# A change to a kernel

A Trainium2 kernel in raw Bass. Each change is traced through the code before it is run; then its result is given, and at the end why.

## The inputs

From the reference program:

~~~python
D_MODEL = 1024
BATCH = 1
SEQ = 256
DEPTH = 2
N_A_LAYERS = DEPTH // 2
N_B_LAYERS = DEPTH - N_A_LAYERS
LRU_WIDTH = 1280
LRU_BLOCK = 256
LRU_HEADS = LRU_WIDTH // LRU_BLOCK
CONV_WIDTH = 4
LRU_C = 8.0
N_HEADS = 8
N_KV_HEADS = 4
HEAD_DIM = 128
KV_GROUP = N_HEADS // N_KV_HEADS
MOBA_BLOCK = 256
MOBA_TOPK = 3
Q_CHUNK = 16
REL_BUCKETS = 32
REL_MAX_DIST = 128
D_FF = -(-8 * D_MODEL // (3 * 256)) * 256
RMS_EPS = 1e-6
NEG_INF = -1e30
N_META = 16
CHUNK = 128
PAD = CHUNK - N_META
EPS = 1e-6
CONV_A_WIDTH = D_MODEL
CONV_A_K = 3
SSD_HEAD_DIM = 64
SSD_HEADS = D_MODEL // SSD_HEAD_DIM
SSD_INNER = SSD_HEADS * SSD_HEAD_DIM
SSD_GROUPS = 4
SSD_STATE = 128
SSD_CONV_K = 4
SSD_CONV_DIM = SSD_INNER + 2 * SSD_GROUPS * SSD_STATE
RET_HEADS = 4
RET_QK_DIM = 256
RET_V_DIM = D_MODEL // RET_HEADS
RET_WIDTH = RET_HEADS * RET_V_DIM
ROPE_BASE = 10000.0
SB_HEADS = 8
SB_HEAD_DIM = D_MODEL // SB_HEADS
SB_WIDTH = SB_HEADS * SB_HEAD_DIM
N_BRANCH = 4
BRANCH_WIDTH = D_MODEL
def setup_inputs(seed=0):
    out = dict(first_inputs(seed))
    for name, value in second_inputs(seed + 1).items():
        if name != "x":
            out[name + "_2"] = value
    return out
def setup_inputs(seed=0):
    import zlib
    import numpy as np
    out = dict(_drawn_inputs(seed))
    spreads = {}
    factors = {'norm_mix': 4.208,
     'norm_ffn': 3.295,
     'lru_b_gates': 8.0,
     'kv_mod_b': 3.901,
     'kv_norm': 8.0,
     'ssd_conv_b_2': 2.855,
     'ssd_norm_2': 3.995,
     'norm_ffn_post_2': 3.164}
    for name, (base, spread) in spreads.items():
        noise = np.random.default_rng([zlib.crc32(name.encode()), seed]).standard_normal(out[name].shape)
        drawn = base * np.exp(spread * noise) if base else spread * noise
        out[name] = __import__('jax').numpy.asarray(drawn.astype(out[name].dtype))
    for name, factor in factors.items():
        out[name] = (out[name] * factor).astype(out[name].dtype)
    return out
~~~

## The kernel

This version passes the check below. Parts that the changes do not touch are left out, as marked.

~~~python
from collections import namedtuple
from contextlib import ExitStack
import numpy as np
import concourse.bass as bass
from concourse import mybir
F32 = mybir.dt.float32
F32R = mybir.dt.float32r
ALU = mybir.AluOpType
ACT = mybir.ActivationFunctionType
AX = mybir.AxisListType
P = 128
D = 1024
SEQ = 256
META = 16
TOK = META + SEQ
# ... lines 16 to 18 left out
FF = 2816
FT = FF // P
EPS = 1e-6
BANKS = 4
NS = 8
HI_AHEAD = 6
LO_AHEAD = 5
KB = 8
KEYS = ((0, 128), (128, 128), (256, 16))
SEG = ((0, 0, 272), (272, 128, 144), (416, 256, 16))
PACK = 432
MOD_SECTIONS = 14
MOD_TILES = MOD_SECTIONS * DT8
MOD_FIRST = 2 * DT8
# ... lines 33 to 38 left out
for _name, _w in PARAMS:
    PCOL[_name] = _n
    _n += _w
PCOLS = _n
CONSTS = [("ident", 128), ("suffix", 128), ("incl", PACK), ("strict", PACK), ("decay", 4 * PACK),
          ("cos", TOK), ("sin", TOK)]
CCOL, _n = {}, 0
for _name, _w in CONSTS:
    CCOL[_name] = _n
    _n += _w
CCOLS = _n
BIASW = 384
# ... lines 51 to 60 stand in the diff
        self.count = {s: self.units for s in SIGNALS.get(kind, ())}
        if raw and kind in ("act", "vtok"):
            self.count["gated"] = raw
        if raw and kind == "glu":
            self.count["gated"] = self.count["joined"] = raw // 2
    def order(self):
        if self.kind in ("merge", "merge_split"):
            return [(t, 0) for t in (0, 2, 4, 6, 1, 3, 5, 7)] + \
                [(4 * i + j, 0) for i in range(2, self.n // 4) for j in (0, 2, 1, 3)]
        if len(self.parts) > 1:
            return [(4 * i + j, q) for i in range(self.n // 4) for q in range(len(self.parts)) for j in range(4)]
        return [(t, 0) for t in range(self.n)]
    def groups(self):
        if self.kind in ("merge", "merge_split"):
            return [[x] for x in self.seq[:4]] + [self.seq[4:6], self.seq[6:8]] + [[x] for x in self.seq[8:]]
        return [self.seq[:self.lead]] + [[x] for x in self.seq[self.lead:]]
SHIFT = {"mix0": 0, "ffn0": 24, "kv": 48, "mix1": 64, "ffn1": 88}
RAW_AT = {4: (0, 1), 5: (2, 3), 6: (4,), 7: (5, 6)}
SIGNALS = {"conv_split": ("mixed", "high", "low"), "conv_silu": ("mixed", "high"), "vtok": ("turned", "copied"),
           "glu": ("high", "low"), "conv_gate": ("high", "low"), "merge_split": ("mixed", "high", "low"),
           "rotate": ("mixed",)}
def plan():
    seq = dict(off=META, T=SEQ)
    ph = [Phase("lru_x", "conv_split", 10, lead=4, mods=8, **seq), Phase("lru_gates", "gates", 10, "XC", (4,), mods=6, **seq),
# ... lines 85 to 97 stand in the diff
               Phase(f"up_a{l}", "merge", 16, "HY", l=l, **tail),
               Phase(f"dt{l}", "dt", 1, l=l), Phase(f"s_x{l}", "conv_silu", 8, l=l),
               Phase(f"s_bc{l}", "conv_silu", 8, l=l, t0=8), Phase(f"s_z{l}", "act", 8, l=l),
               Phase(f"r_q{l}", "rotate", 8, l=l), Phase(f"r_k{l}", "rotate", 8, l=l),
               Phase(f"up_b{l}", "merge", 16, "HB", l=l, **tail),
               Phase(f"r_v{l}", "vtok", 8, l=l), Phase(f"r_g{l}", "act", 8, l=l),
               Phase(f"up_c{l}", "merge", 16, "HY", l=l, **tail),
               Phase(f"b_v{l}", "vtok", 8, l=l), Phase(f"b_kq{l}", "act", 16, l=l),
               Phase(f"up_d{l}", "merge_split", 16, "HY", l=l, **tail),
               Phase(f"mix_out{l}", "act", 8, "M", l=l, norm=f"post{l}", lead=4, **tail),
               Phase(f"ffn_up{2 + l}", "glu", 44, l=l, lead=4, raw=44, raw_of=f"fpre{l}", raw_rhs="H", **tail),
               Phase(f"ffn_down{2 + l}", "act", 8, "F", (8, 8, 6), l=l, norm=f"fpost{l}", **tail)]
    count = {s: 0 for s in ("mixed", "high", "low", "turned", "copied", "gated", "joined")}
    used, first, g = [0] * BANKS, 0, 0
    for p in ph:
# ... lines 113 to 116 left out
        tiles = list(dict.fromkeys(t for t, _ in p.order()))
        p.bank, p.use = [0] * p.n, [0] * p.n
        for i, t in enumerate(tiles):
            p.bank[t] = b = (first + i) % BANKS
# ... lines 121 to 123 left out
        first = (first + p.n + p.n % 2) % BANKS
        p.seq = []
        for t, q in p.order():
            p.seq.append(Chunk(g, t, q, sum(p.parts[:q]), p.parts[q], q == len(p.parts) - 1, g % NS, g // NS))
            g += 1
        m = len(p.seq)
        if p.kind == "resid":
            m = [x.g for x in p.seq if x.t == 4][-1] - p.seq[0].g
        p.mods_at = [(i + 1) * p.mods // m - i * p.mods // m if i < m else 0 for i in range(len(p.seq))]
    at = MOD_FIRST
    for p in ph:
        p.mod_tiles = []
        for n in p.mods_at:
            p.mod_tiles.append(list(range(at, at + n)))
            at += n
    assert at == MOD_TILES, at
    return ph
class Own:
# ... lines 142 to 146 left out
    def wait(self, ins=None, back=0):
        if ins is not None:
            self.mark(ins)
        self.eng.wait_ge(self.sem, self.n - back)
def flat(buf, t, off, n):
    if len(buf.shape) == 2:
        pitch = 384 if buf.shape[1] == 8 * 384 else TOK
        at = t * pitch + off
        return buf[:, at:at + n]
    return buf[:, t, off:off + n]
def col(buf, c):
    return buf[:, c:c + 1]
def two_layer_pair(nc, a, out):
# ... lines 160 to 162 left out
    with ctx:
        base = nc.sbuf_base + 31 & ~31
        top = [base]
        def place(name, shape, dt=F32, at=None):
            size = int(np.prod(shape[1:])) * 4
            if at is None:
                at = top[0]
                top[0] = at + (size + 31 & ~31)
            assert at + size <= nc.sbuf_usable_end, (name, at + size - nc.sbuf_usable_end)
            return nc.alloc_sbuf_tensor_at(name, shape, dt, offset=at)
        raw_at = top[0]
        raw = place("raw", [P, NS, KB * P])
        w_lo = place("w_lo", [P, NS, KB * P], F32R, at=raw_at)
        w_hi = place("w_hi", [P, NS, KB * P], F32R)
# ... lines 177 to 182 left out
        BT = place("bias_t", [P, 8, SEQ], at=m_at)
        M2 = place("lru_m2", [P, LT - 2, SEQ], at=m_at)
        OH = place("onehot", [32, BIASW], at=m_at)
        RB = place("rel_bias", [32, 8], at=m_at + 4 * BIASW)
        BR = place("bias_row", [8, BIASW], at=m_at + 8 * BIASW)
        CI = place("conv_in", [P, BANKS, TOK + 4])
        CO = place("conv_out", [P, BANKS, TOK])
        ACS = place("acs", [16, TOK])
        RSTD = place("rstd", [P, TOK])
        PV = place("params", [P, PCOLS])
        CS = place("consts", [P, CCOLS])
        ONES = place("ones", [P, P])
        MOD = place("mod", [P, MOD_TILES])
        MACC = place("mod_acc", [P, MOD_TILES])
        SM = place("small", [P, 224])
        region = top[0]
# ... lines 199 to 204 stand in the diff
        META8, SUM2 = tiles("meta_scaled", [P, DT8, META], 46), tiles("sum2", [P, TOK], 47)
        MW8 = place("mod_raw_first", [P, MOD_FIRST, D], at=region)
        MW = tiles("mod_raw", [P, MOD_RING, D], 50)
        CBC = place("silu_c", [P, D], at=region + (50 * TOK * 4 + 31 & ~31) + MOD_RING * D * 4)
        XCh, XCl = tiles("xc_hi", [P, LT, TOK], 0, F32R), tiles("xc_lo", [P, LT, TOK], LT, F32R)
        YB, XC = tiles("y_branch", [P, LT, SEQ], 20), tiles("xc", [P, LT, SEQ], 30)
        LA = tiles("lru_a", [P, LT, SEQ], 40)
        Yh, Yl = tiles("y_hi", [P, DT8, TOK], 0, F32R), tiles("y_lo", [P, DT8, TOK], 8, F32R)
        AK, AQ = tiles("a_k", [P, 4, SEQ], 16), tiles("a_q", [P, 8, SEQ], 20)
        AV = tiles("a_v", [P, 2, 512], 28)
        AL, APT = tiles("a_logits", [P, 2, 384], 32), tiles("a_probs_t", [P, 2, 384], 35)
        U = tiles("u", [P, DT8, TOK + 2], 16)
        XS, BC, Z = tiles("s_xs", [P, 8, TOK], 16), tiles("s_bc", [P, 8 * TOK], 24), tiles("s_z", [P, 8, TOK], 32)
        XT = tiles("s_xdt", [P, 3, D], 40)
        CB = tiles("s_cb", [P, 4, PACK], 0)
        SE = tiles("s_decay", [P, 3, PACK], 6.4)
        SQ, SR = tiles("s_squares", [P, 2, TOK], 11.3), tiles("s_roots", [P, 2, TOK], 13.4)
        YBh, YBl = tiles("yb_hi", [P, DT8, TOK], 16, F32R), tiles("yb_lo", [P, DT8, TOK], 32, F32R)
        AB = tiles("acs_rows", [P, 8, TOK], 24)
        SD = tiles("s_dt", [16, 7, TOK], 6.4)
        RSQ, RRT = tiles("r_squares", [P, 8, TOK], 43.2), tiles("r_roots", [P, 4, TOK], 39.2)
        RQ, RK = tiles("r_q", [P, 8 * TOK], 51.3), tiles("r_k", [P, 8 * TOK + P - 16], 59.3)
        RV, RG, RP = tiles("r_v", [P, 3, D], 16), tiles("r_g", [P, 8, TOK], 28), tiles("r_p", [P, 2, PACK], 36)
        BK, BV, BQ = tiles("b_k", [P, 8 * 384], 16), tiles("b_v", [P, 3, D], 28), tiles("b_q", [P, 8 * TOK], 40)
        ZS, SA, SS, SW = (tiles(n, [P, 2, PACK], 48 + 4 * i) for i, n in enumerate(("b_z", "b_a", "b_s", "b_w")))
        Mh, Ml = tiles("m_hi", [P, DT8, TOK], 16, F32R), tiles("m_lo", [P, DT8, TOK], 24, F32R)
        bank = [ctx.enter_context(nc.psum_tensor(f"stream{i}", [P, 512], F32)) for i in range(BANKS)]
        B = [ctx.enter_context(nc.psum_tensor(f"side{i}", [P, 512], F32)) for i in range(4)]
        def sem(name):
            return ctx.enter_context(nc.semaphore(name))
# ... lines 235 to 259 left out
        stat_no = {n: i for i, n in enumerate(["mix0", "ffn0", "kv", "ffn1", "pre0", "post0", "fpre0", "fpost0", "pre1",
                                               "post1", "fpre1", "fpost1"])}
        raw_first, at = {}, 0
        for n in ("ffn0", "kv", "ffn1", "pre0", "fpre0", "pre1", "fpre1"):
            raw_first[n] = at + (n in SHIFT or n == "pre0")
            at = raw_first[n] + DT8
# ... lines 266 to 287 left out
        def make_low(eng, g):
# ... lines 289 to 292 left out
            eng.tensor_tensor(w_lo[:, x.slot, 0:x.kb * P], raw[:, x.slot, 0:x.kb * P],
                              w_hi[:, x.slot, 0:x.kb * P].bitcast(F32), ALU.subtract).then_inc(lo_ready, 1)
        block = ctx.enter_context(nc.Block())
        @block.sync
        def _(sp):
# ... lines 298 to 304 left out
            def load(p, x):
# ... lines 306 to 308 left out
                sp.dma_start(raw[:, x.slot, 0:x.kb * P], src[:, x.at * P:(x.at + x.kb) * P])\
                    .then_inc(raw_ready[x.slot], 16)
            sp.dma_start(CBC[:, :], a["c"].to_broadcast([P, D])).then_inc(loaded["c"], 16)
            sp.dma_start(PV[:, :], a["params"]).then_inc(loaded["params"], 16)
            sp.dma_start(MOD[:, :], a["mod_b"]).then_inc(loaded["mod_b"], 16)
# ... lines 314 to 323 left out
            for p, x in chunks_all[4:]:
# ... lines 325 to 329 left out
                if p.name.startswith("s_bc") and x is p.seq[4]:
# ... lines 331 to 334 left out
                if p.name.startswith("r_q") and x is p.seq[7]:
                    sp.wait_ge(side["cb_done"], 4 * (p.l + 1))
                    sp.dma_start(AB[:, :, :], acs_rows[p.l][8:16].unsqueeze(0).to_broadcast([P, 8, TOK])).then_inc(side["acs_high"], 16)
                if p.name == "lru_x" and x is p.seq[-1]:
                    sp.wait_ge(side["bias_row"], 1)
                    sp.dma_start(bias_rows, BR[:, :].unsqueeze(1).to_broadcast([8, P, BIASW])).then_inc(side["bias_out"], 16)
                if p.name == "ffn_up0" and x is p.seq[12]:
# ... lines 342 to 353 left out
        def _(pool):
            own = Own(pool, pool_own)
            def add_up(sem_, first, src, total, off, n, done):
                for k in range(1, DT8):
                    pool.wait_ge(sem_, first + k + 1)
                    before = src[:, 0, off:off + n] if k == 1 else total[:, 0:n]
                    ins = pool.tensor_tensor(total[:, 0:n], before, src[:, k, off:off + n], ALU.add)
                    if k < DT8 - 1:
                        own.wait(ins)
                    else:
                        ins.then_inc(done, 1)
            for p in ph:
                if p.name == "ffn_down1":
                    pool.wait_ge(squares2, 1)
                    add_up(squares2, 1, M, SUM2, 0, TOK, squares2_added)
                if p.name.startswith("mix_out"):
                    add_up(squares, 8 * stat_no[f"fpre{p.l}"], S8, SUM1, p.off, p.T, squares_added)
                if p.name == "ffn_down2":
                    add_up(squares, 8 * stat_no["pre1"], S8, SUM1, 0, TOK, squares_added)
        @block.tensor
        def _(pe):
            def three(ps, x, wcol, rhs, k, off, n, first, last):
                W = slice(wcol * P, (wcol + 1) * P)
# ... lines 377 to 382 stand in the diff
                pe.wait_ge(bank_free[s], p.use[t])
                if t % 2 == 0:
                    pe.wait_ge(sig["low"], by["lru_x"].base["low"] + t + 2)
                for g in range(2):
                    for k in range(2):
                        last = three(bank[s][:, g * SEQ:(g + 1) * SEQ], x, 2 * g + k, rhs_of["XC"],
                                     2 * (t // 2) + k, 0, SEQ, k == 0, k == 1)
                last.then_inc(chunk_done, 1)
            def group(p, xs, ready, seen, beside=None):
                for x in xs:
                    pe.wait_ge(lo_ready, x.g + 1)
                    if x.part == 0:
                        pe.wait_ge(bank_free[p.bank[x.t]], p.use[x.t])
                off = 0 if p.rhs == "XC" else p.off
                merge = p.kind in ("merge", "merge_split")
                for k in range(max(x.kb for x in xs)):
                    if beside is not None and k in beside:
                        beside[k]()
                    for x in xs:
                        if k >= x.kb:
                            continue
                        raw = x.t < p.raw
                        if raw:
                            if k + 1 > seen[1]:
                                seen[1] = k + 1
                                pe.wait_ge(raw_lo, raw_first[p.raw_of] + k + 1)
                        elif ready is not None and (not merge or x.t % 2) and x.at + k + 1 > seen[0]:
                            seen[0] = x.at + k + 1
# ... lines 411 to 418 stand in the diff
                s = p.bank[t]
                b = B[t % 2]
                if p.raw:
                    pe.wait_ge(sig["gated"], p.base["gated"] + t + 1)
                else:
                    pe.wait_ge(bank_free[s], p.use[t] + 1)
                pe.wait_ge(sig["copied"], p.base["copied"] + t + 1)
                keys = KEYS if p.T == TOK else KEYS[:2]
                for i, (q, n) in enumerate(keys):
                    last = pe.transpose(b[0:n, i * P:(i + 1) * P], CO[:, s, q:q + n], ident)
                last.then_inc(sig["turned"], 1)
            def sum_up(name, n):
                pe.wait_ge(squares_added, stat_no[name])
                last = pe.matmul(B[0][:, 0:n], ONES[:, :], SUM1[:, 0:n], start=True, stop=True)
                if name == "pre0":
                    last = pe.matmul(B[1][:, 0:TOK], ONES[:, :], SUM2[:, 0:TOK], start=True, stop=True)
                last.then_inc(sum_done, 1)
            def attention():
# ... lines 437 to 442 left out
                def turn_probs(h):
# ... lines 444 to 446 left out
                    for i in range(3):
                        last = pe.transpose(B[2][:, i * P:(i + 1) * P], AL[:, h % 2, i * P:(i + 1) * P], ident)
                    last.then_inc(side["att_t"], 1)
                def values(h):
# ... lines 451 to 453 left out
                    v = slice(h // 2 * P, (h // 2 + 1) * P)
# ... lines 455 to 457 left out
                def head(i):
                    if 2 <= i <= 9:
                        turn_probs(i - 2)
                    if i < 8:
                        pe.wait_ge(bank_free[by["q"].bank[i]], by["q"].use[i] + 1)
# ... lines 463 to 468 left out
            def packed_scores(b, key, kt, q, qt, tiles=1, pitch=TOK):
                for n, (c, q0, w) in enumerate(SEG):
                    for i in range(tiles):
                        at = pitch * (kt + i) + n * P
                        last = pe.matmul(b[:, c:c + w], key[:, at:at + P], q[:, TOK * (qt + i) + q0:TOK * (qt + i) + q0 + w],
                                         start=i == 0, stop=i == tiles - 1)
                return last
            def weighted(b, v, vcols, w):
                for n, (c, q0, m) in enumerate(SEG):
                    last = pe.matmul(b[:, q0:q0 + m], v[:, n, vcols], w[:, c:c + m], start=n == 0, stop=n == 2)
                return last
            def state_space(l):
                def turn_steps():
                    pe.wait_ge(side["dt_acs"], l + 1)
                    for i in range(2):
                        for n, (q, w) in enumerate(KEYS):
                            src = SD[0:16, 6, q:q + w] if i == 0 else ACS[0:16, q:q + w]
                            last = pe.transpose(B[0][0:w, 48 * i + 16 * n:48 * i + 16 * n + 16], src, CS[0:16, 0:16])
                    last.then_inc(side["dt_turned"], 1)
                def turn_x(m):
# ... lines 489 to 495 left out
                    for j in range(4):
                        last = pe.transpose(B[1 + m % 3][0:w, j * P:(j + 1) * P], XS[:, 4 * half + j, q:q + w], ident)
                    last.then_inc(side["x_turned"], 1)
# ... lines 499 to 512 left out
                def outputs(h):
# ... lines 514 to 516 left out
                    weighted(B[h % 3], XT, slice(h // 2 * P, h // 2 * P + P), SE[:, h % 3]).then_inc(side["head_y"], 1)
# ... lines 518 to 532 left out
            def retention(l):
# ... lines 534 to 540 left out
                def outputs(h):
                    pe.wait_ge(side["v_centered"], 4 * l + h + 1)
                    pe.wait_ge(side["ret_p"], 4 * l + h + 1)
                    for e in range(2):
# ... lines 545 to 547 left out
                        weighted(B[2 + e], RV, slice(t * P, (t + 1) * P), RP[:, h % 2]).then_inc(side["ret_y"], 1)
# ... lines 549 to 563 left out
            def stick_breaking(l):
                p = by[f"b_kq{l}"]
                pe.wait_ge(sig["copied"], by[f"b_v{l}"].end["copied"] + 2)
                def scores(h):
                    for t in (2 * h, 2 * h + 1):
                        pe.wait_ge(bank_free[p.bank[t]], p.use[t] + 1)
# ... lines 570 to 585 left out
                def outputs(h):
# ... lines 587 to 589 left out
                    weighted(B[3], BV, slice(h * P, (h + 1) * P), SW[:, h % 2]).then_inc(side["sb_o"], 1)
# ... lines 591 to 599 left out
            def run(name, ready=None, beside=None, inside=None):
                p = by[name]
                seen = [0, 0]
                for i, xs in enumerate(p.groups()):
                    if p.kind == "gates":
                        gates(p, xs[0])
                    else:
                        first = i == 0 and p.raw and p.kind != "vtok"
# ... lines 608 to 627 left out
            for k in range(DT8):
                pe.wait_ge(squares, k + 1)
                last = pe.matmul(B[0][:, 0:SEQ], ONES[:, :], S8[:, k, META:], start=k == 0, stop=k == DT8 - 1)
            last.then_inc(sum_done, 1)
# ... lines 632 to 663 left out
        def _(act):
            own = Own(act, act_own)
            table_set = [None]
            def make_high(g):
# ... lines 668 to 670 left out
                act.wait_ge(raw_ready[x.slot], 16 * (x.gen + 1))
                act.copy(w_hi[:, x.slot, 0:x.kb * P], raw[:, x.slot, 0:x.kb * P]).then_inc(hi_ready, 1)
# ... lines 673 to 684 left out
            def tile(p, x):
# ... lines 686 to 692 left out
                if p.kind in ("conv_split", "conv_silu"):
                    act.wait_ge(chunk_done, done)
                    act.copy(CI[:, s, 3:3 + p.T], bank[s][:, 0:p.T]).then_inc(bank_free[s], 1)
                    if p.kind == "conv_silu":
                        act.wait_ge(bank_free[s], free)
                        act.wait_ge(sig["high"], p.base["high"] + t - 3)
                        act.activation(CO[:, s, 0:p.T], CI[:, s, 0:p.T], ACT.Identity,
                                       bias=col(PV, PCOL["ssd_conv_b"] + 16 * p.l + p.t0 + t),
                                       scale=col(PV, PCOL["ssd_conv_w"] + 64 * p.l + p.t0 + t)).then_inc(tapped, 1)
# ... lines 702 to 712 left out
                elif p.kind == "vtok":
# ... lines 714 to 717 left out
                    act.copy(CO[:, s, 0:p.T], bank[s][:, 0:p.T]).then_inc(bank_free[s], 1)
# ... lines 719 to 722 left out
                elif p.kind == "act":
# ... lines 724 to 730 left out
                    if p.norm:
                        act.activation(flat(S8, t, off, p.T), bank[s][:, 0:p.T], ACT.Square).then_inc(squares, 1)
# ... lines 733 to 739 left out
                if p.kind == "glu" and t < p.raw:
# ... lines 741 to 745 left out
                    else:
                        cut()
                        act.wait_ge(sig["joined"], p.base["joined"] + t // 2 + 1)
                        act.copy(flat(Fh, t // 2, p.off, p.T), CO[:, s - 1, 0:p.T]).then_inc(sig["high"], 1)
# ... lines 750 to 752 left out
                if p.kind in ("glu", "merge", "merge_split") and t % 2 == 0:
                    func = {"glu": ACT.Silu}.get(p.kind, ACT.Sigmoid)
                    act.wait_ge(chunk_done, done)
                    if merge and t >= 8:
                        act.wait_ge(bank_free[p.bank[t - 7]], p.use[t - 7] + 1)
                    if p.name.startswith("up_a") and t == 0:
                        act.wait_ge(sig["low"], by[f"a_b{p.l}"].end["low"])
                    act.activation(CI[:, c, 3:3 + p.T], bank[s][:, 0:p.T], func).then_inc(bank_free[s], 1)
                if p.kind in ("glu", "merge", "merge_split") and t % 2:
# ... lines 762 to 764 left out
                    if p.kind == "glu":
                        act.copy(flat(Fh, q, p.off, p.T), CO[:, c, 0:p.T]).then_inc(sig["high"], 1)
# ... lines 767 to 796 left out
                if p.kind == "resid":
# ... lines 798 to 804 left out
                    if p.norm == "pre0":
                        act.activation(M[:, t, META:], X[:, t, META:], ACT.Square,
                                       scale=col(PV, PCOL["final_norm"] + t)).then_inc(squares2, 1)
                    return
                cut()
            def raw_meta():
                act.wait_ge(scale_ready, scale_no["pre0"] + 1)
# ... lines 812 to 842 left out
            def inverse_root(src, dst, scale, ready, no, done):
                act.wait_ge(ready, no)
                own.wait(act.activation(dst, src, ACT.Ln, bias=SM[:, EPSC:EPSC + 1], scale=scale))
# ... lines 846 to 849 left out
            def root_twice():
                log_exp()
                act.wait_ge(sum_done, stat_no["pre0"] + 1)
                act.activation(RSTD[:, 0:META], B[1][:, 0:META], ACT.Ln, bias=SM[:, EPSC:EPSC + 1], scale=1.0 / D)
                own.wait(act.activation(RSTD[:, META:], B[1][:, META:TOK], ACT.Ln, bias=SM[:, EPSQ:EPSQ + 1], scale=1.0 / D))
                act.activation(RSTD[:, :], RSTD[:, :], ACT.Exp, scale=-0.5).then_inc(rstd_ready, 1)
                inverse_root(B[0][:, 0:SEQ], R1[:, :], 1.0 / D, sum_done, stat_no["pre0"] + 1, root1_ready)
            def high_h(name, k, off, n, dst):
# ... lines 858 to 860 left out
                else:
                    act.activation(dst[:, k, off:off + n], S8[:, k, off:off + n], ACT.Identity,
                                   bias=MOD[:, SHIFT[name] + k:SHIFT[name] + k + 1]).then_inc(h_hi, 1)
# ... lines 864 to 868 left out
            def softplus(z, u, ln, w, no):
                log_exp()
                if no > 1:
                    d = by[f"dt{no - 2}"]
                    act.wait_ge(bank_free[d.bank[0]], d.use[0] + 1)
                own.wait(act.activation(u, z, ACT.Abs))
# ... lines 875 to 886 left out
            def input_factor(t):
                act.wait_ge(side["gate_m2"], t + 1)
                m = M2[:, t, :] if t < 8 else CO[:, t - 8, 0:SEQ]
                own.wait(act.activation(m, m, ACT.Ln, bias=SM[:, EPSC + 1:EPSC + 2]))
# ... lines 891 to 917 left out
            def state_space(l):
                def head(i):
                    if i < 16:
# ... lines 921 to 931 left out
                        own.wait(ins)
# ... lines 933 to 967 left out
            def stick_breaking(l):
                log_exp()
                def soft(h):
# ... lines 971 to 977 left out
                    own.wait(act.activation(SA[:, b, :], SA[:, b, :], ACT.Exp, scale=-1.0))
# ... lines 979 to 1068 left out
        def _(dve):
            own = Own(dve, vec_own)
            tt, ts, stt = dve.tensor_tensor, dve.tensor_scalar, dve.scalar_tensor_tensor
            def low(dst, src, high):
                return tt(dst, src, high.bitcast(F32), ALU.subtract)
            def mod_tile(m):
# ... lines 1075 to 1082 left out
                stt(w, w, 1.0, CBC[:, :], ALU.mult, ALU.mult, accum_out=MACC[:, m:m + 1]).then_inc(mod_done, 1)
                if m % DT8 == DT8 - 1 and m >= MOD_FIRST:
                    mod_section(m // DT8, 1)
            def mod_section(j, n):
                dve.wait_ge(mod_done, DT8 * (j + n))
                c = slice(DT8 * j, DT8 * (j + n))
                own.wait(tt(MOD[:, c], MACC[:, c], MOD[:, c], ALU.add))
            resid_gate = {"lru_out": 16, "ffn_down0": 40, "attn_out": 80, "ffn_down1": 104}
# ... lines 1091 to 1093 left out
            def tile(p, x, mods):
                t, s = x.t, p.bank[x.t]
                done, T = x.g + 1, p.T
                def cut():
                    make_low(dve, x.g + LO_AHEAD)
                    for m in mods:
                        mod_tile(m)
                if not x.final:
                    cut()
                    return
                if t < p.raw:
                    out_of_root(p, x)
                if p.kind in ("conv_split", "conv_silu"):
                    at = t + p.t0
# ... lines 1108 to 1110 left out
                    if p.kind == "conv_split":
                        own.wait(ts(CO[:, s, 0:T], CI[:, s, 0:T], col(PV, w0 + at), col(PV, b0 + at), ALU.mult, ALU.add))
                    else:
                        dve.wait_ge(tapped, 16 * p.l + p.t0 + t + 1)
                    for j in range(1, 4):
                        dst = flat(XC, t, 0, T) if p.kind == "conv_split" and j == 3 else CO[:, s, 0:T]
                        ins = stt(dst, CI[:, s, j:j + T], col(PV, w0 + names[2] * j + at), CO[:, s, 0:T],
                                  ALU.mult, ALU.add)
                        if j < 3:
                            own.wait(ins)
# ... lines 1121 to 1125 left out
                        if t == p.n - 1:
                            low_conv(p, t)
                    return
                if p.kind == "vtok":
                    cut()
                    if t:
                        take_values(p, t - 1)
                    if t == p.n - 1:
                        take_values(p, t)
                    return
                if p.kind == "resid":
                    for k in RAW_AT.get(t, ()):
# ... lines 1138 to 1143 stand in the diff
                c4 = q % BANKS if p.kind in ("merge", "merge_split") else p.bank[t - t % 2]
                if p.kind in ("glu", "merge", "merge_split") and t % 2 and t >= p.raw:
                    dve.wait_ge(chunk_done, done)
                    dve.wait_ge(bank_free[p.bank[t - 1]], p.use[t - 1] + 1)
                    f = CI[:, c4, 3:3 + T]
                    if p.name in ("up_a0", "up_a1"):
                        dst = flat(M, q, p.off, T)
                    else:
                        dst = CO[:, c4, 0:T]
                    tt(dst, f, bank[s][:, 0:T], ALU.mult).then_inc(bank_free[s], 1)
                    if p.kind in ("merge", "merge_split") and not p.name.startswith("up_a"):
                        dve.wait_ge(bank_free[s], p.use[t] + 1)
                        m = flat(M, q, p.off, T)
                        if p.kind == "merge":
                            tt(m, m, dst, ALU.add).then_inc(merged, 1)
                        else:
                            tt(dst, m, dst, ALU.add).then_inc(sig["mixed"], 1)
                if p.kind == "conv_gate":
                    w0 = PCOL["conv_a"] + 24 * p.l
                    own.wait(ts(CO[:, s, 0:T], flat(U, t, 0, T), col(PV, w0 + t), None, ALU.mult))
                    for j in (1, 2):
                        own.wait(stt(CO[:, s, 0:T], flat(U, t, j, T), col(PV, w0 + 8 * j + t), CO[:, s, 0:T],
                                     ALU.mult, ALU.add))
                    dve.wait_ge(chunk_done, done)
                    tt(CI[:, s, 3:3 + T], CO[:, s, 0:T], bank[s][:, 0:T], ALU.mult).then_inc(bank_free[s], 1)
# ... lines 1169 to 1172 left out
                if p.kind == "rotate" and t % 2:
                    e = s - 1
                    dve.wait_ge(chunk_done, done)
                    p1, p2 = bank[e][:, 0:T], bank[s][:, 0:T]
# ... lines 1177 to 1184 left out
                    tt(flat(dst, 2 * q + 1, 0, T), t3, t4, ALU.add).then_inc(sig["mixed"], 1)
# ... lines 1186 to 1188 left out
                if p.norm and t == p.n - 1:
                    if p.kind == "resid":
                        raw_low(p.norm, t, META, SEQ)
# ... lines 1192 to 1196 left out
                if p.norm and t > 1:
# ... lines 1198 to 1202 left out
            def add_squares(p, t):
                dve.wait_ge(squares, 8 * stat_no[p.norm] + t + 1)
# ... lines 1205 to 1207 left out
                if t < DT8 - 1:
                    own.wait(ins)
                elif p.norm != "pre0":
                    ins.then_inc(squares_added, 1)
                else:
                    own.wait(ins)
                    dve.wait_ge(squares2_added, 1)
                    stt(SUM2[:, META:], total, EPS, SUM2[:, META:], ALU.mult, ALU.add).then_inc(squares_added, 1)
            def raw_meta():
# ... lines 1217 to 1221 left out
                dve.wait_ge(raw_hi, raw_first["pre0"])
# ... lines 1223 to 1236 left out
            def out_of_root(p, x):
                t, s, T = x.t, p.bank[x.t], p.T
                if t == 0:
                    dve.wait_ge(rstd_ready, stat_no[p.raw_of] + 1)
                dve.wait_ge(chunk_done, x.g + 1)
                ps, root = bank[s][:, p.lead_in:p.lead_in + T], RSTD[:, 0:T]
# ... lines 1243 to 1248 left out
                tt(dst, ps, root, ALU.mult).then_inc(bank_free[s], 1)
                if p.kind in ("glu", "cx") and t % 2:
# ... lines 1251 to 1256 left out
                    if p.lead_in:
                        stt(CO[:, s - 1, 0:T], dst, SM[:, c:c + 1], f, ALU.add, ALU.mult).then_inc(sig["joined"], 1)
                    else:
                        tt(CO[:, s - 1, 0:T], dst, f, ALU.mult).then_inc(sig["joined"], 1)
            def take_values(p, t):
# ... lines 1262 to 1268 left out
                if V is RV and t % 2:
# ... lines 1270 to 1272 left out
                    own.wait(dve.tensor_reduce(m, v, AX.X, ALU.add))
# ... lines 1274 to 1288 left out
            def low_h(name, k, off, n, hi, lo):
                dve.wait_ge(h_hi, 8 * split_no[name] + k + 1)
                if name in SHIFT:
                    c = SHIFT[name] + k
                    stt(lo[:, k, off:off + n], S8[:, k, off:off + n], MOD[:, c:c + 1], hi[:, k, off:off + n].bitcast(F32),
                        ALU.add, ALU.subtract).then_inc(h_lo, 1)
                else:
                    low(lo[:, k, 0:off + n], S8[:, k, 0:off + n], hi[:, k, 0:off + n]).then_inc(h_lo, 1)
            def mod_scale(name, g):
                c = SHIFT[name] + 8
                own.wait(stt(SM[:, GS:GS + 8], MOD[:, c:c + 8], 1.0, PV[:, g:g + 8], ALU.add, ALU.mult))
            def new_x(name, raw, off, n):
                dve.wait_ge(rstd_ready, stat_no[name] + 1)
                for k in range(DT8 + 2):
                    if k < DT8:
                        own.mark(tt(S8[:, k, off:off + n], M[:, k, off:off + n], RSTD[:, 0:n], ALU.mult))
                    if 1 <= k <= DT8:
                        own.wait(back=1 if k < DT8 else 0)
                        xk = X[:, k - 1, off:off + n]
                        tt(xk, xk, S8[:, k - 1, off:off + n], ALU.add).then_inc(x_new, 1)
# ... lines 1309 to 1313 left out
            def softplus(z, u, ln, w, d, tmp, dst, no):
                dve.wait_ge(sp_u, no)
                ts(w, u, 1.0, None, ALU.add).then_inc(sp_w, 1)
                dve.wait_ge(sp_w, no)
                own.wait(ts(d, w, -1.0, None, ALU.add))
                own.wait(ts(tmp, d, 1e-30, None, ALU.max))
                own.wait(dve.reciprocal(tmp, tmp))
                own.wait(tt(tmp, tmp, u, ALU.mult))
                dve.wait_ge(sp_ln, no)
                own.wait(tt(tmp, tmp, ln, ALU.mult))
                own.wait(stt(d, d, 0.0, u, ALU.is_equal, ALU.mult))
                own.wait(tt(tmp, tmp, d, ALU.add))
                own.wait(stt(dst, z, 0.0, tmp, ALU.max, ALU.add))
            def recurrence_beside(name):
                def decay(t):
# ... lines 1329 to 1331 left out
                    own.wait(tt(a2, LA[:, t, :], LA[:, t, :], ALU.mult))
                    stt(m, a2, 1.0, m, ALU.add, ALU.mult).then_inc(side["gate_m2"], 1)
# ... lines 1334 to 1344 left out
            def scan(t):
                dve.wait_ge(side["gate_sqrt"], t + 1)
                m = M2[:, t, :] if t < 8 else CO[:, t - 8, 0:SEQ]
                own.wait(tt(XC[:, t, :], XC[:, t, :], m, ALU.mult))
                own.wait(dve.tensor_tensor_scan(XC[:, t, :], LA[:, t, :], XC[:, t, :], 0.0, ALU.mult, ALU.add))
# ... lines 1350 to 1352 left out
            def attention():
                dve.wait_ge(loaded["bias"], 16)
                def logits(h):
# ... lines 1356 to 1360 left out
                    own.wait(stt(AL[:, b, P:], B[b][:, P:384], P ** -0.5, BT[:, h, :], ALU.mult, ALU.add))
                    m = SM[:, AMX + 2 * b:AMX + 2 * b + 2]
                    dve.tensor_reduce(m[:, 0:1], AL[:, b, 0:P], AX.X, ALU.max)
                    own.wait(dve.tensor_reduce(m[:, 1:2], AL[:, b, P:], AX.X, ALU.max))
                    ts(m, m, -1.0, None, ALU.mult).then_inc(side["att_max"], 1)
                def probs(h):
# ... lines 1367 to 1369 left out
                    own.wait(dve.reciprocal(sm, sm))
# ... lines 1371 to 1384 left out
            def step_sizes(l):
                softplus(SD[:, 0, :], SD[:, 1, :], SD[:, 2, :], SD[:, 3, :], SD[:, 4, :], SD[:, 5, :], SD[:, 6, :], 2 + l)
                own.wait(ts(SD[:, 5, :], SD[:, 6, :], SM[0:16, EA + l:EA + l + 1], -1.0, ALU.mult, ALU.mult))
                dve.tensor_tensor_scan(ACS[:, :], ONES[0:16, 0:1].to_broadcast([16, TOK]), SD[:, 5, :], 0.0,
                                       ALU.mult, ALU.add).then_inc(side["dt_acs"], 1)
            def state_space(l):
# ... lines 1391 to 1433 left out
                def add_group(g):
                    dve.wait_ge(side["y_squared"], 4 * l + g + 1)
                    tt(SQ[:, 0, :], SQ[:, 0, :], SQ[:, 1, :], ALU.add).then_inc(side["y_sq"], 1)
# ... lines 1437 to 1464 left out
            def retention(l):
# ... lines 1466 to 1472 left out
                def gate(h):
                    dve.wait_ge(side["ret_copy"], 8 * l + 2 * h + 2)
                    tt(RSQ[:, 2 * h, :], RSQ[:, 2 * h, :], RSQ[:, 2 * h + 1, :], ALU.add).then_inc(side["y_sq"], 1)
                    for t in (2 * h, 2 * h + 1):
                        dve.wait_ge(bank_free[p.bank[t]], p.use[t] + 1)
# ... lines 1478 to 1486 left out
                own.wait()
# ... lines 1488 to 1494 left out
            def stick_breaking(l):
                def head(i):
                    n8 = 8 * l + i
                    if i < 8:
# ... lines 1499 to 1502 left out
                        own.wait(stt(SS[:, b, :], ZS[:, b, :], 0.0, SA[:, b, :], ALU.max, ALU.add))
                        tt(SS[:, b, :], SS[:, b, :], strict, ALU.mult).then_inc(side["sb_sp"], 1)
                    if 1 <= i <= 8:
# ... lines 1506 to 1509 left out
                        own.wait(tt(SW[:, b, :], ZS[:, b, :], B[2][:, 0:PACK], ALU.subtract))
# ... lines 1511 to 1548 left out
            own.wait(ts(SM[:, SPT:SPT + LT], SM[:, DTT + 16:DTT + 16 + LT], 8.0, None, ALU.mult))
            dve.wait_ge(side["bias_sum"], 1)
            own.wait(dve.tensor_copy(BR[:, :], B[1][0:8, 0:BIASW]))
# ... lines 1552 to 1568 left out
            dve.wait_ge(rstd_ready, stat_no["kv"] + 1)
# ... lines 1570 to 1581 left out
            def beside_cx(l):
                def first(t):
# ... lines 1584 to 1594 left out
            for l in range(2):
# ... lines 1596 to 1599 left out
                own.wait()
# ... lines 1601 to 1628 left out
def chunks(w, kb=8):
# ... lines 1630 to 1634 left out
def constants():
# ... lines 1636 to 1639 left out
    for (c, q0, w), (k0, kn) in zip(SEG, KEYS):
# ... lines 1641 to 1643 left out
        for h in range(4):
            at = CCOL["decay"] + h * PACK + c
# ... lines 1646 to 1659 left out
def layout(i):
# ... lines 1661 to 1685 left out
    kv = chunks(f["w_kv"])
# ... lines 1687 to 1691 left out
    for l in range(2):
        w, at = f["w_in_2"][l], [0]
# ... lines 1694 to 1723 left out
~~~

## The check

Each version is built for the chip and then run in the instruction-level simulator with its race detector on. The run must end, and the outputs must be finite and agree with the reference within bounds. A version can fail by a data race, a semaphore race, a deadlock, NaN or inf, wrong values, a read of memory that it has not written, or a refusal by the build. The simulator fills memory that was never written with NaN and refuses most reads of bytes that still belong to an earlier tile.

## Change 1, to the kernel above

~~~diff
--- before.py
+++ after.py
@@ -51,10 +51,11 @@
 Chunk = namedtuple("Chunk", "g t part at kb final slot gen")
 class Phase:
     def __init__(self, name, kind, n, rhs="H", parts=(8,), off=0, T=TOK, l=0, t0=0, norm=None, lead=1, mods=0,
-                 raw=0, raw_of=None, raw_rhs=None):
+                 raw=0, raw_of=None, raw_rhs=None, wide=False):
         self.name, self.kind, self.n, self.parts, self.rhs = name, kind, n, parts, rhs
         self.off, self.T, self.l, self.t0, self.norm, self.lead, self.mods = off, T, l, t0, norm, lead, mods
         self.raw, self.raw_of, self.raw_rhs = raw, raw_of, raw_rhs
+        self.wide = wide
         self.lead_in = 2 if raw_of in SHIFT else 0
         pair = kind in ("glu", "cx", "merge", "merge_split", "rotate")
         self.units = n // 2 if pair else n
@@ -85,13 +86,13 @@
           Phase("lru_y", "act", 10, **seq),
           Phase("lru_out", "resid", 8, "XC", (5, 5), norm="ffn0", mods=10, **seq),
           Phase("ffn_up0", "glu", 44, lead=4, mods=34, raw=4, raw_of="ffn0", raw_rhs="RA", **seq),
-          Phase("ffn_down0", "resid", 8, "F", (8, 8, 6), norm="kv", mods=18, **seq),
+          Phase("ffn_down0", "resid", 8, "F", (8, 8, 6), norm="kv", mods=18, wide=True, **seq),
           Phase("kv_k", "act", 4, lead=4, raw=4, raw_of="kv", raw_rhs="H", **seq),
           Phase("kv_v", "vtok", 4, raw=4, raw_of="kv", raw_rhs="H", **seq),
           Phase("q", "act", 8, "Y", mods=8, **seq),
           Phase("attn_out", "resid", 8, norm="ffn1", lead=4, mods=4, **seq),
           Phase("ffn_up1", "glu", 44, lead=4, mods=8, raw=4, raw_of="ffn1", raw_rhs="RA", **seq),
-          Phase("ffn_down1", "resid", 8, "F", (8, 8, 6), norm="pre0", **seq)]
+          Phase("ffn_down1", "resid", 8, "F", (8, 8, 6), norm="pre0", wide=True, **seq)]
     for l in range(2):
         tail = seq if l else {}
         ph += [Phase(f"a_cx{l}", "cx", 16, l=l, lead=4, raw=16, raw_of=f"pre{l}", raw_rhs="RB"), Phase(f"a_b{l}", "conv_gate", 8, l=l),
@@ -199,6 +200,8 @@
         def tiles(name, shape, tile, dt=F32):
             return place(name, shape, dt, at=region + (int(tile * TOK) * 4 + 31 & ~31))
         Fh, Fl = tiles("f_hi", [P, FT, TOK], 0, F32R), tiles("f_lo", [P, FT, TOK], FT, F32R)
+        assert FT * TOK * 4 % 32 == 0
+        FF2 = tiles("f_both", [P, 2, FT, TOK], 0, F32R)
         RAh, RAl = tiles("ra_hi", [P, DT8, TOK], 28, F32R), tiles("ra_lo", [P, DT8, TOK], 36, F32R)
         RBh, RBl = tiles("rb_hi", [P, DT8, TOK], 48, F32R), tiles("rb_lo", [P, DT8, TOK], 56, F32R)
         R1, SUM1 = tiles("rstd_final", [P, SEQ], 44), tiles("sum1", [P, TOK], 45)
@@ -377,6 +380,10 @@
                 pe.matmul(ps, w_hi[:, x.slot, W], rhs[0][:, k, off:off + n], start=first, stop=False)
                 pe.matmul(ps, w_hi[:, x.slot, W], rhs[1][:, k, off:off + n], start=False, stop=False)
                 return pe.matmul(ps, w_lo[:, x.slot, W], rhs[0][:, k, off:off + n], start=False, stop=last)
+            def wide(ps, x, wcol, k, off, n, first, last):
+                W = slice(wcol * P, (wcol + 1) * P)
+                pe.matmul(ps, w_hi[:, x.slot, W], FF2[:, :, k, off:off + n], start=first, stop=False)
+                return pe.matmul(ps[:, 0:n], w_lo[:, x.slot, W], Fh[:, k, off:off + n], start=False, stop=last)
             def gates(p, x):
                 s, t = p.bank[x.t], x.t
                 pe.wait_ge(lo_ready, x.g + 1)
@@ -411,8 +418,12 @@
                             pe.wait_ge(ready[0], ready[1] + seen[0])
                         rhs = rhs_of[p.rhs[x.t % 2] if merge else p.raw_rhs if raw else p.rhs]
                         more = p.lead_in if raw else 0
-                        last = three(bank[p.bank[x.t]][:, 0:p.T + more], x, k, rhs, x.at + k, off - more, p.T + more,
-                                     x.part == 0 and k == 0, x.final and k == x.kb - 1)
+                        if p.wide:
+                            last = wide(bank[p.bank[x.t]][:, :], x, k, x.at + k, off, p.T, x.part == 0 and k == 0,
+                                        x.final and k == x.kb - 1)
+                        else:
+                            last = three(bank[p.bank[x.t]][:, 0:p.T + more], x, k, rhs, x.at + k, off - more, p.T + more,
+                                         x.part == 0 and k == 0, x.final and k == x.kb - 1)
                         if k == x.kb - 1:
                             last.then_inc(chunk_done, 1)
             def turn(p, t):
@@ -1138,6 +1149,8 @@
                         raw_low(p.norm, k, META, SEQ)
                     dve.wait_ge(chunk_done, done)
                     xr = flat(X, t, META, SEQ)
+                    if p.wide:
+                        own.wait(stt(xr, bank[s][:, SEQ:], col(MOD, resid_gate[p.name] + t), xr, ALU.mult, ALU.add))
                     stt(xr, bank[s][:, 0:SEQ], col(MOD, resid_gate[p.name] + t), xr, ALU.mult, ALU.add)\
                         .then_inc(bank_free[s], 1)
                 q = t // 2
~~~

### Trace

1. The hunks, in order.
- `Phase.__init__` gains `wide=False` and stores `self.wide`.
- `plan`: `ffn_down0` and `ffn_down1` get `wide=True`. Both are kind "resid", rhs "F", parts (8, 8, 6), off 16, T 256.
- SBUF: a new tensor `FF2`, [128, 2, 22, 272], F32R, at tile 0, where `Fh` also starts, plus an assert.
- TensorE: new `wide`, two matmuls, reading `w_hi`, `w_lo`, `FF2`, `Fh`.
- `group`: wide phases call `wide` on `bank[...][:, :]`, all 512 columns; `chunk_done` stays on the last matmul.
- VectorE: in "resid", one more `stt` from `bank[s][:, SEQ:]` into `xr`, under `own.wait`.

2. Does `FF2` lie exactly over `Fh` and `Fl`? FT = 2816 / 128 = 22 and TOK = 272. `Fh` takes 22 × 272 × 4 = 23936 bytes from `region`. `Fl` starts at `region + (int(22 * 272) * 4 + 31 & ~31)`; 23936 = 748 × 32, so nothing is rounded and the assert holds. `FF2[:, 0]` is `Fh` and `FF2[:, 1]` is `Fl`, byte for byte. `FF2` ends at 47872 bytes, where `Fl` ends, so `top` is unmoved and the space assert in `place` sees no new maximum.

3. Are the operands of the first matmul legal? `FF2[:, :, k, 16:272]` has 128 partitions in dim 0, then step 22 × 272 = 5984 elements with count 2, then 256 contiguous elements. The step is below the row length of 11968 and below 32768, so it stays inside the partition and fits the 16-bit field. The moving size is 2 × 256 = 512, and the output `bank[s][:, :]` is 512 fp32 columns: the Trainium skill, "PSUM — Partial Sum Buffer", allows one matmul up to one bank of 512 columns, which this fills exactly. For the last k, 21, the highest element read is 5984 + 21 × 272 + 271 = 11967, the final element of the row. The output pattern is [128, 512] and the moving one [128, 2, 256]; element counts agree. Whether the builder also compares the dims one by one, the Trainium skill does not say.

4. Do the written-bits give the right sums? Take tile t = 0. The order for three parts is tiles 0..3 part 0, tiles 0..3 part 1, tiles 0..3 part 2, then the same for tiles 4..7; four consecutive tiles take four different banks by `(first + i) % BANKS`. At part 0, k = 0, `start=True` clears the bits of the whole bank and writes all 512 columns: 0..255 get w_hi·Fh, 256..511 get w_hi·Fl. The second matmul, `start=False`, adds w_lo·Fh onto 0..255, whose bits the first one just set. For k = 1 to 7, for part 1 (`x.at + k` = 8..15) and part 2 (16..21), `first` is false and both halves accumulate. The same page states that the last-matmul flag behaves like no flag, so `stop=last` on the 256-column matmul alone leaves columns 256..511 with their full sum. Matmuls complete in program order by the Trainium skill, "TensorE: Matmul & The Clock Gate", so `chunk_done` on the `w_lo` matmul also covers the 512-column one issued just ahead of it.

5. Is the arithmetic kept? `three` summed hi·hi + hi·lo + lo·hi in one place. Now columns 0..255 hold A = hi·hi + lo·hi and 256..511 hold C = hi·lo. VectorE computes xr + gate·C, then adds gate·A, which is xr + gate·(A + C) up to fp32 rounding. Both `stt` use the same `col(MOD, resid_gate[p.name] + t)`: columns 40..47 for `ffn_down0`, 104..111 for `ffn_down1`. Column j of C belongs to token 16 + j, as does column j of `flat(X, t, META, SEQ)`.

6. Who writes the bytes that `FF2` reads? No instruction writes under the name `FF2`. ScalarE writes `flat(Fh, q, p.off, p.T)` and increments `sig["high"]`; the write of `Fl`, and the `ready` argument passed for `ffn_down`, are in lines left out. What the printed lines show is that the wait `pe.wait_ge(ready[0], ready[1] + seen[0])` precedes the `if p.wide` branch unchanged, and that `wide` reads precisely the bytes `three` read after that wait: `rhs[0][:, k, 16:272]` and `rhs[1][:, k, 16:272]`. Columns 0..15 of each tile, which the glu phase with off 16 does not fill, stay unread.

7. Could the simulator refuse the read because the bytes were written under another name? It refuses bytes that still belong to an earlier tile. This kernel is raw Bass with fixed addresses, and the bytes in question were written by the glu phase just ahead, after every earlier occupant of tile 0 onward, as the legal read through `Fh` in the same function requires. The kernel holds a write under one name on the bytes of another: `sp.dma_start(raw[:, x.slot, ...])` lands on the bytes of `w_lo`, but `make_low` rewrites them as `w_lo` ahead of the matmul, so that case settles nothing. The Trainium skill does not say how names over one address are tracked. On the printed lines the bytes are written, current and ordered; this remains the open risk.

8. Does the wider use of the bank race? Columns 256..511 are now written from part 0 onward, after `pe.wait_ge(bank_free[p.bank[x.t]], p.use[x.t])`, which guards the bank as a whole. On VectorE the new `stt` follows `dve.wait_ge(chunk_done, done)` with `done = x.g + 1` of the final chunk, since `if not x.final` returns earlier. `own.wait` holds until it has finished, so the second `stt` reads the updated `xr`, and `bank_free[s]` rises only after both reads of the bank. Tile 4 reuses the bank of tile 0 and waits on that increment. Other engines touch the bank or `X[:, t]` no earlier than before; their waits are partly left out, but the increment they could use has not moved forward.

9. Do counts shift? `chunk_done` and `bank_free` get one increment each as before. `own.wait(ins)` marks and waits through `self.n`, which is relative, and `back` is used inside `new_x` only among its own marks. The preceding `raw_low` calls handle tiles k from `RAW_AT`, all smaller than t (4: 0, 1; 7: 5, 6), so they do not overlap `xr`. The new `stt` has one PSUM tensor input, an SBUF input and an SBUF pointer scalar, all from partition 0, which VectorE permits. The added wait depends only on VectorE itself and closes no cycle.

10. Weighing. Layout, sizes, written-bits, arithmetic and semaphores all close on printed lines. The riskiest new access is the read of `FF2[:, :, k, off:off + n]`, bytes written as `Fh` and `Fl`; its order is closed by `pe.wait_ge(ready[0], ready[1] + seen[0])` and its address by the assert on `FT * TOK * 4 % 32`. A refusal of the aliased read would come first among failures at run time, and a refusal of the three-dim moving operand would come at build, but neither follows from the printed lines. The forecast is a pass.

Verdict before the run: it passes the check (chance of passing: 62 in 100).

### Result

The version read memory that it had not written, or went out of bounds.

~~~text
RuntimeError: Attempt to read data for sbuf tensor f_both_74 (id: 31) accessed memory that's potentially conflicting with
  - f_hi_72 (line 173, 
~~~

## Trying a fix

The message refuses a read through `f_both` (id 31) because the accessed memory potentially conflicts with `f_hi`; line 173 belongs to the `f_hi` entry, and the text is cut there. Step 7 left this open. `FF2 = tiles("f_both", ...)` set it off: it is a third allocation over the 47872 bytes of `Fh` and `Fl`. ScalarE writes `flat(Fh, ...)`, and `Fl` is likely written under its own name too. TensorE then reads `FF2[:, :, k, off:off + n]`, while the bytes still belong to the other names. A repair must give writes and reads one owner. Making `Fh` and `Fl` views of `FF2` does so for every writer and reader, the left-out ones included, without a copy and without losing the wide matmul. No other printed line of the change allocates over live bytes.

~~~diff
--- before.py
+++ after.py
@@ -200,7 +200,6 @@
         def tiles(name, shape, tile, dt=F32):
             return place(name, shape, dt, at=region + (int(tile * TOK) * 4 + 31 & ~31))
-        Fh, Fl = tiles("f_hi", [P, FT, TOK], 0, F32R), tiles("f_lo", [P, FT, TOK], FT, F32R)
-        assert FT * TOK * 4 % 32 == 0
         FF2 = tiles("f_both", [P, 2, FT, TOK], 0, F32R)
+        Fh, Fl = FF2[:, 0, :, :], FF2[:, 1, :, :]
         RAh, RAl = tiles("ra_hi", [P, DT8, TOK], 28, F32R), tiles("ra_lo", [P, DT8, TOK], 36, F32R)
         RBh, RBl = tiles("rb_hi", [P, DT8, TOK], 48, F32R), tiles("rb_lo", [P, DT8, TOK], 56, F32R)
~~~

Every write through `Fh` or `Fl` now belongs to `f_both`, the name that `wide` reads. Addresses, space and counts stay the same; `Fl` starts 5984 elements in, so the removed assert has nothing left to guard. The risks are a left-out use that needs a tensor instead of a view, and a memory check that spans the gap between the halves, where columns 0 to 15 may belong to `ra_hi` or `ra_lo`. A pass is more likely. Chance of passing: 77 in 100.

The patched version passed the check.

The pass confirms that the views serve every use of `Fh` and `Fl`, left-out ones included, and that the gap brought no refusal. By the code the patch only quiets the check: addresses, instructions and waits are the same as before, though the patched version was not run on a chip. It gives up the assert and nothing of the wide matmul. That `Fl` is written under its own name stays a guess at left-out lines.

## Why change 1 failed

The rule comes from the message and the check's description: the simulator refuses most reads through one SBUF tensor of bytes last written through another at the same address. Before the change `three` read these bytes through `Fh` and `Fl`; the printed writes of the first half also go through `Fh`, while the writes of `Fl` are left out. `make_low` still writes `w_lo` under its own name. By the code only the checker objects: a chip would read the same bytes; not run on a chip.

The trace in hindsight. Step 6 found the deciding fact: "No instruction writes under the name `FF2`." Step 7 asked the right question and then let it go: "On the printed lines the bytes are written, current and ordered; this remains the open risk." It took a legal read through `Fh` as a sign that a read through `FF2` is legal. It was right that `raw` and `w_lo` settle nothing: there the overlapping name is rewritten under itself before its read, which `FF2` never is. The separate `alloc_sbuf_tensor_at(name, ...)` call in `place`, with the check's stated refusal, pointed to a refused read.

Step 10 rightly closed the order by the wait and the address "by the assert on `FT * TOK * 4 % 32`", but neither shows which tensor the bytes belong to. Its "neither follows from the printed lines" was false for the aliased read. The other refusal it weighed, of the three-dim moving operand, did not come: the patched version keeps that operand and passed. A small slip in step 2: `top` is unmoved because `place` with `at` given never advances it. The counts 5984, 11967 and 47872 hold.

To carry over. When a change allocates a new SBUF tensor over existing ones and reads through it, look whether the bytes read were last written under the new tensor's name. If they were not, expect the simulator to refuse the read even though addresses and waits are right; slices of a single allocation passed here.
